# A change to a kernel

A Trainium2 kernel in raw Bass. Each change is traced through the code before it is run; then its result is given, and at the end why.

## The inputs

From the reference program:

~~~python
D_MODEL = 2048
BATCH = 1
SEQ = 1024
DEPTH = 1
DEC_BATCH = 8
DEC_SEQ = 1
PAST_LEN = 1024
PAGE_SIZE = 128
N_META = 16
POOL_WINDOWS = (2, 4, 8, 16)
N_POOL_GROUPS = len(POOL_WINDOWS)
POOL_W = D_MODEL // 2
POOL_GROUP = POOL_W // N_POOL_GROUPS
POOL_PAD = max(POOL_WINDOWS) - 1
ATTN_W = D_MODEL // 2
HEAD_DIM = 128
N_HEADS = ATTN_W // HEAD_DIM
N_KV_HEADS = 2
GQA_GROUP = N_HEADS // N_KV_HEADS
N_IDX_HEADS = 16
IDX_DIM = 64
TOPK_MAX = 256
Q_BLOCK = 128
D_MIX = POOL_W + ATTN_W
SPLIT_WIDTHS = (POOL_W, POOL_W, N_HEADS * HEAD_DIM, N_KV_HEADS * HEAD_DIM, N_KV_HEADS * HEAD_DIM,
                ATTN_W, N_IDX_HEADS * IDX_DIM, IDX_DIM, N_IDX_HEADS)
D_IN_PROJ = sum(SPLIT_WIDTHS)
RMS_EPS = 1e-6
kernel_name = 'hymba_pool_dsa_alibi_step'
_drawn_inputs = setup_inputs
def setup_inputs(seed: int = 0) -> dict:
    key = jax.random.key(seed)
    ks = jax.random.split(key, 14)
    n_pages = PAST_LEN // PAGE_SIZE
    n_used = DEC_BATCH * n_pages
    n_phys = n_used + max(1, n_used // 4)
    nrm = jax.random.normal
    page_table = jax.random.permutation(ks[0], n_phys)[:n_used].reshape(DEC_BATCH, n_pages).astype(jnp.int32)
    return {
        'x_prompt': nrm(ks[1], (BATCH, SEQ, D_MODEL), jnp.float32),
        'x_sample': nrm(ks[2], (DEC_BATCH, DEC_SEQ, D_MODEL), jnp.float32),
        'cache_k': nrm(ks[3], (DEPTH, n_phys, PAGE_SIZE, N_KV_HEADS, HEAD_DIM), jnp.float32),
        'cache_v': nrm(ks[4], (DEPTH, n_phys, PAGE_SIZE, N_KV_HEADS, HEAD_DIM), jnp.float32),
        'cache_idx_k': nrm(ks[5], (DEPTH, n_phys, PAGE_SIZE, IDX_DIM), jnp.float32),
        'state_pool': nrm(ks[6], (DEPTH, DEC_BATCH, POOL_PAD, POOL_W), jnp.float32),
        'page_table': page_table,
        'meta_tokens': nrm(ks[7], (N_META, D_MODEL), jnp.float32),
        'norm_g': 1.0 + 0.1 * nrm(ks[8], (DEPTH, D_MODEL), jnp.float32),
        'w_in': nrm(ks[9], (DEPTH, D_MODEL, D_IN_PROJ), jnp.float32) * D_MODEL ** -0.5,
        'w_pool': nrm(ks[10], (DEPTH, N_POOL_GROUPS, POOL_GROUP, POOL_GROUP), jnp.float32) * POOL_GROUP ** -0.5,
        'pool_scale': 1.0 + 0.1 * nrm(ks[11], (DEPTH, POOL_W), jnp.float32),
        'w_out': nrm(ks[12], (DEPTH, D_MIX, D_MODEL), jnp.float32) * D_MIX ** -0.5,
        'final_norm_g': 1.0 + 0.1 * nrm(ks[13], (D_MODEL,), jnp.float32),
    }
def setup_inputs(seed=0):
    import zlib
    import numpy as np
    out = dict(_drawn_inputs(seed))
    spreads = {}
    factors = {}
    for name, (base, spread) in spreads.items():
        noise = np.random.default_rng([zlib.crc32(name.encode()), seed]).standard_normal(out[name].shape)
        drawn = base * np.exp(spread * noise) if base else spread * noise
        out[name] = jnp.asarray(drawn.astype(out[name].dtype))
    for name, factor in factors.items():
        out[name] = (out[name] * factor).astype(out[name].dtype)
    return out
~~~

## The kernel

This version passes the check below. Parts that the changes do not touch are left out, as marked.

~~~python
from contextlib import ExitStack
import concourse.bass as bass
import numpy as np
from concourse import mybir
F32 = mybir.dt.float32
F32R = mybir.dt.float32r
I32 = mybir.dt.int32
ALU = mybir.AluOpType
ACT = mybir.ActivationFunctionType
AX = mybir.AxisListType
D = 2048
META, SEQ, NSAMP = 16, 1024, 8
# ... lines 13 to 17 left out
HEADS, KVH, HD = 8, 2, 128
IH, ID = 16, 64
PAST, PAGE, NPAGES = 1024, 128, 8
# ... lines 21 to 23 left out
C_U, C_ZP, C_Q, C_K, C_V, C_ZA, C_QI, C_KI, C_WI = np.cumsum(
    [0, POOLW, POOLW, HEADS * HD, KVH * HD, KVH * HD, HEADS * HD, IH * ID, ID]).tolist()
# ... lines 26 to 34 left out
BANK = 512
# ... lines 36 to 39 left out
NPROB = 3
# ... lines 41 to 49 left out
def banks(width):
    return [(c, min(BANK, width - c)) for c in range(0, width, BANK)]
# ... lines 52 to 54 left out
def constants():
# ... lines 56 to 61 left out
    c[32:40, K_TQ + NTILE - 1] = -PAST
# ... lines 63 to 72 left out
def build(nc, io):
# ... lines 74 to 87 left out
    with ExitStack() as top:
        def sem(name):
            return top.enter_context(nc.semaphore(name))
        def sb(name, shape, dt=F32, ctx=top):
            return ctx.enter_context(nc.sbuf_tensor(name, shape, dt))
        ps = top.enter_context(nc.psum_tensor("ps", [128, 8, BANK], F32))
        psf = ps[:, :, :].rearrange("p b c -> p (b c)")
        cst = sb("cst", [128, K_S])
        ident = cst[:, K_ID:K_ID + 128]
        pages = sb("pages", [1, NSAMP * NPAGES], I32)
        with ExitStack() as c1:
            wslot = sb("wslot", [128, 4, NPAGES, KVH * HD], F32, c1)
        wraw = sb("wraw", [128, 4, HALF, 128])
        whi = sb("whi", [128, 2, HALF, 128], F32R)
        wlo = sb("wlo", [128, 2, HALF, 128], F32R)
        with ExitStack() as c1:
# ... lines 104 to 109 stand in the diff
            qin = sb("qin", [128, 2, HEADS, 128], F32, c1)
            qh = sb("qh", [128, 2, HEADS, 128], F32R, c1)
            ql = sb("ql", [128, 2, HEADS, 128], F32R, c1)
            slot = sb("slot", [128, 2, NPAGES, KVH * HD], F32, c1)
            with ExitStack() as c2:
                prob = sb("prob", [128, NPROB, 4, L], F32, c2)
# ... lines 116 to 126 stand in the diff
        with ExitStack() as c1:
            late = sb("late", [128, 2 * KT, T], F32, c1)
        ahi = sb("ahi", [128, KT, T], F32R)
        alo = sb("alo", [128, KT, T], F32R)
        with ExitStack() as c1:
            xt = sb("xt", [128, 3, D], F32, c1)
# ... lines 133 to 138 left out
        with ExitStack() as c1:
            with ExitStack() as c2:
                fh6 = sb("fh6", [128, 6, D], F32, c2)
            with ExitStack() as c2:
                orow = sb("orow", [128, 4, T], F32, c2)
            with ExitStack() as c2:
                under = sb("under", [128, 6 * D], F32, c2)
                fst = sb("fst", [128, 10, NTILE], F32, c2)
        score = sb("score", [128, sum(keys_of(i) for i in TOPK_TILES)])
        m8 = sb("m8", [128, len(TOPK_TILES), 8])
        with ExitStack() as c1:
# ... lines 150 to 153 left out
            with ExitStack() as c2:
                rsc = sb("rsc", [128, PAST + 1], F32, c2)
                ikt = sb("ikt", [128, PAST + 1], F32, c2)
            khi = sb("khi", [128, L], F32R, c1)
            klo = sb("klo", [128, L], F32R, c1)
            with ExitStack() as c2:
                qst = sb("qst", [128, 2, IH // 2, 128], F32R, c2)
                qraw = sb("qraw", [128, IH // 2, 128], F32, c2)
                relub = sb("relub", [128, L], F32, c2)
            with ExitStack() as c2:
                qbd = sb("qbd", [128, 4, 128], F32, c2)
                iload1 = sb("iload1", [128, NPAGES, 2, ID], F32, c2)
                beside = sb("beside", [128, 4, 128], F32, c2)
                iload0 = sb("iload0", [128, NPAGES, 2, ID], F32, c2)
        with ExitStack() as c1:
# ... lines 169 to 171 left out
            pw = sb("pw", [128, 2, GROUP], F32, c1)
            pu = sb("pu", [128, 2, T], F32, c1)
            pt = sb("pt", [128, 2, T], F32, c1)
            with ExitStack() as c2:
                pz = sb("pz", [128, 2, T], F32, c2)
            ulast = sb("ulast", [128, POOLW // 128, PAD + NSAMP], F32, c1)
# ... lines 178 to 185 stand in the diff
            qsamp = sb("qsamp", [128, HEADS, NSAMP], F32, c1)
            zsamp = sb("zsamp", [128, HEADS, NSAMP], F32, c1)
            ast = sb("ast", [128, 3, NPROB, 4], F32, c1)
            sst64 = sb("sst64", [64, 3], F32, c1)
            osamp = sb("osamp", [128, HEADS, NSAMP], F32, c1)
            vtail = sb("vtail", [128, KVH, T - 128 * (NTILE - 1)], F32, c1)
            with ExitStack() as c2:
                kin = sb("kin", [128, KVH, T], F32, c2)
            with ExitStack() as c2:
                vnew = sb("vnew", [1, NSAMP * KVH * HD], F32, c2)
        dead = late[:, :, 0:BANK]
# ... lines 197 to 203 left out
        S = {}
        for name in ("cst_in", "g_in", "x_in0", "x_in1", "x_in2", "x_sq", "x_rms", "x_sqrt", "x_scaled", "x_scaled_rest",
                     "x_turned", "a_hi", "a_lo", "w_in0", "w_in1", "w_in2", "w_in3", "w_hi", "w_lo", "w_used",
                     "evac", "stored0", "stored1", "small", "pages_in", "state_in", "ul_in", "ul_turned", "ul_kept", "ul_out", "st_summed", "st_kept", "psg_kept",
                     "p_in", "p_mixed", "p_mm", "p_scaled", "p_gated", "p_stored", "pool_step",
                     "spos_in", "kin_in", "vin_in", "aq_in0", "aq_in1", "az_in0", "az_in1",
                     "kvtok_kept0", "kvtok_kept1", "kv_out", "kv_turned", "gated", "o_stored0", "o_stored1",
                     "pv_mm", "vnew_in", "sv_used", "so_copied", "so_turned", "ck_in0", "ck_in1", "cv_in0", "cv_in1", "cv0_in4",
                     "cv0_in5", "cv0_in6", "cv0_in7", "cv1_in4", "cv1_in5", "cv1_in6", "cv1_in7",
                     "sgated", "os_stored", "o_in0", "o_in1", "o_in2", "o_in3", "o_hi", "o_lo",
# ... lines 214 to 220 stand in the diff
                     "ik0_in0", "ik0_in1", "ik1_in0", "ik1_in1", "ik_turned", "ik_copied", "qb_ready", "slogits", "srelu", "ssum", "ssum_kept",
                     "wcol_in", "ikn_in", "maxed", "taken", "outs"):
            S[name] = sem(name)
        block = top.enter_context(nc.Block())
        B_MAIN = 1 + NQI
        B_OUT = B_MAIN + NMAIN
# ... lines 227 to 247 left out
        def load_block(q, n, src, width=128, i=None, guard=True):
            for s in range(2):
                load_half(q, n, s, src, width, 0 if i is None else i, guard)
        def split_hi(act, n, s, width=128, i=None, first=False):
            p = pair(n)
            add1, add4 = (0, 0) if i is None else (i, 4 * i)
# ... lines 254 to 257 left out
            nc.scalar.activation(hi[:, s, :, 0:width], wraw[:, 2 * p + s, :, 0:width],
                                 ACT.Copy).then_inc(S["w_hi"], 1)
        def split_lo(dve, n, s, width=128, i=None):
            p = pair(n)
            add = 0 if i is None else 4 * i
            dve.wait_ge(S["w_hi"], 2 * n + s + 1 + add)
            hi, lo = (whi, wlo) if n else (khi0, klo0)
            nc.vector.tensor_tensor(lo[:, s, :, 0:width], wraw[:, 2 * p + s, :, 0:width],
                                    hi[:, s, :, 0:width].bitcast(F32), ALU.subtract).then_inc(S["w_lo"], 1)
        def project(pe, n, width=128, i=None, first=False):
            add2, add4 = (0, 0) if i is None else (2 * i, 4 * i)
# ... lines 269 to 277 left out
        def step(n, a, width=128, chunks=None):
            s, k = divmod(a, HALF)
            hi, lo = (whi, wlo) if n else (khi0, klo0)
            for w, parts in ((hi, (ahi, alo)), (lo, (ahi,))):
                for m in parts:
                    for c in range(len(chunks_of(n))) if chunks is None else chunks:
                        t0, tn = chunks_of(n)[c]
                        last = nc.tensor.matmul(ps[0:width, 3 * pair(n) + c, 0:tn], w[:, s, k, 0:width],
                                                m[:, a, t0:t0 + tn],
                                                start=(a == 0 and w is hi and m is ahi),
                                                stop=(a == KT - 1 and w is lo))
# ... lines 289 to 338 left out
        def step_dve(dve, n, a):
            if weights_at(n, a) is not None:
                split_lo(dve, n + 1, weights_at(n, a))
        def logit_column(u, w):
            return 1536 if u % 2 == 0 else 3072 - (w - 2 * BANK if w > 2 * BANK else 0)
        def relu_of(u):
            return relua if u % 2 == 0 else relub
        def load_index_keys(q, j, half):
# ... lines 347 to 352 left out
            first = half * NPAGES // 2
            for b in range(2):
                for k, page in enumerate(page_ids(q, 2 * j + b, first, NPAGES // 2)):
# ... lines 356 to 360 left out
        def final_rows(t):
            if t < 6:
                return fh6[:, t, :].rearrange("p (s c) -> p s c", c=BANK)
# ... lines 364 to 370 left out
        def load_pages(q, src, dst, b, half, arrived):
            first = half * NPAGES // 2
            for k, page in enumerate(page_ids(q, b, first, NPAGES // 2)):
                q.dma_start(dst[:, first + k, :], src[0, bass.ds(page, 1), :, :, :].rearrange("o s d e -> (o s) (d e)")
                            ).then_inc(S[arrived], 16)
        def load_keys(q, b, half):
            if b == 6:
                q.wait_ge(S["p_turned"], blocks_to(len(AUNITS)))
                q.wait_ge(S[f"ck_in{half}"], 8 * 6 * NPAGES)
            load_pages(q, ck, key_slot(b), b, half, f"ck_in{half}")
        def load_values(q, b, half):
            if b >= 4:
                q.wait_ge(S["sk_turned"], KVH * (b + 1))
# ... lines 384 to 389 left out
        def evacuate(act, n, width=128, i=None, func=None, first=False, stored=True, scale=1.0):
            p = parity(n)
            add1, add4 = (0, 0) if i is None else (i, 4 * i)
# ... lines 393 to 395 left out
            f = func or ACT.Copy
# ... lines 397 to 405 left out
        def store_block(act, n, dst, width=128, i=None):
            p = parity(n)
            add2 = 0 if i is None else 2 * i
# ... lines 409 to 411 left out
        ATILES = [8, 7, 6, 5, 4, 3, 2, 1, 0]
        AUNITS = [(i, g) for i in ATILES for g in range(KVH)]
        NHEAD = 4 * len(AUNITS)
        LAG = 7
        def back_blocks(k):
            if k < LAG or k >= NHEAD + LAG:
                return []
            v, r = divmod(k - LAG, 4)
            return [(v, j) for j in quarter(AUNITS[v][0], r)]
        def qbuf(u):
            return (u // KVH) % 2
# ... lines 423 to 429 stand in the diff
            return 7 if u % 2 == 0 else 2
        def blocks_to(u):
            return sum(i + 1 for i, _ in AUNITS[:u])
        def dist_of(i):
            if i in SOFF:
                return score_of(i)
            return dist01[:, 128 * (i * (i + 1) // 2):128 * (i * (i + 1) // 2) + keys_of(i)]
        def page_ids(q, b, first=0, count=NPAGES):
            at = b * NPAGES + first
# ... lines 439 to 442 left out
        def _(sp):
# ... lines 444 to 488 left out
            for what, *x in indexer_order():
                if what == "head" and x[0] % (IH // 2) == 0 and x[0] // (IH // 2) + 1 < len(QUNITS):
                    load_query(x[0] // (IH // 2) + 1)
                if what == "step" and weights_at(*x) is not None and x[0] + 2 < B_MAIN + NX:
# ... lines 493 to 496 left out
            def load_new_keys(j):
                if j:
                    sp.wait_ge(S["slogits"], j)
                with nc.allow_non_contiguous_dma(reason="one new key"):
                    for b in range(2):
                        sp.dma_start(ikt[64 * b:64 * b + 64, PAST:PAST + 1],
# ... lines 503 to 571 left out
            for u, (i, g) in enumerate(AUNITS):
# ... lines 573 to 583 left out
                if u == len(AUNITS) - 2:
                    sp.wait_ge(S["p_turned"], blocks_to(len(AUNITS)))
# ... lines 586 to 600 left out
            for k in range(4, KT):
                if k == POOLW // 128:
# ... lines 603 to 607 left out
                    for p in range(2):
                        sp.wait_ge(S[f"o_stored{p}"], 16 * len(AUNITS[p::2]))
# ... lines 610 to 647 left out
        def _(act):
            def turned_hi(i):
                for q in range(4):
                    act.wait_ge(S["x_turned"], 4 * i + q + 1)
                    c = cols_of(i)
                    nc.scalar.activation(ahi[:, 4 * q:4 * q + 4, 128 * i:128 * i + c],
                                         ps[:, TBANKS[q], :].rearrange("p (k t) -> p k t", k=4)[:, :, 0:c],
                                         ACT.Copy).then_inc(S["a_hi"], 1)
# ... lines 656 to 685 left out
            nc.scalar.activation(khi[:, :], relub[:, :], ACT.Copy).then_inc(S["ki_hi"], 1)
            def query_hi(n):
# ... lines 688 to 692 left out
                nc.scalar.activation(qst[:, n % 2, :, 0:c], qraw[:, :, 0:c], ACT.Copy).then_inc(S["q_hi"], 1)
            query_hi(0)
            act.wait_ge(S["ki_lo"], 1)
            for what, *x in indexer_order():
# ... lines 697 to 709 left out
                nc.scalar.activation(relu_of(u)[0:rows, 0:w], psf[0:rows, o:o + w], ACT.Relu).then_inc(S["relu_done"], 1)
            for what, *x in samples_order():
                if what == "step":
                    step_act(act, *x)
                if what == "turn":
# ... lines 715 to 718 left out
                    nc.scalar.activation(ikt[:, 0:PAST], psf[:, 3072:3072 + PAST], ACT.Copy).then_inc(S["ik_copied"], 1)
# ... lines 720 to 733 left out
            nc.scalar.activation(ulrow[:, :], psf[0:PAD + NSAMP, 3072:4096], ACT.Copy).then_inc(S["ul_kept"], 1)
            act.wait_ge(S["st_summed"], 1)
            nc.scalar.activation(sst[:, :, :], psf[:, 3072:3072 + 64].rearrange("p (c b) -> p c b", b=NSAMP),
                                 ACT.Copy).then_inc(S["st_kept"], 1)
# ... lines 738 to 740 left out
            def pool_group(g, i2, func, first=False, heads=None):
                for q in range(4):
# ... lines 743 to 748 left out
                    if q == 0:
# ... lines 750 to 753 left out
                        nc.scalar.activation(psg[:, :], psc[:, bass.ds(g * 2, 2)], ACT.Copy).then_inc(S["psg_kept"], 1)
# ... lines 755 to 768 left out
            pool_group(0, 0, ACT.Copy, first=True, heads=0)
            with act.Fori(1, 2) as g:
                pool_group(g, g * 2, ACT.Copy, heads=4)
            with act.Fori(2, groups - 1) as g:
                pool_group(g, g * 2, ACT.Copy)
# ... lines 774 to 806 left out
            nc.scalar.activation(akh[:, :, :], kin[:, :, 0:L], ACT.Copy).then_inc(S["ak_hi"], 1)
            def query_parts(s):
# ... lines 809 to 812 left out
                nc.scalar.activation(qh[:, s % 2, :, 0:c], qin[:, s % 2, :, 0:c], ACT.Copy).then_inc(S["aq_hi"], 1)
            query_parts(0)
            nc.scalar.activation(knew[:, :, :], kin[:, :, L:T], ACT.Copy).then_inc(S["knew_kept"], 1)
            for i in range(0, NTILE, 2):
                n = cols_of(i)
                act.wait_ge(S["kv_turned"], i + 1)
                nc.scalar.activation(kvtok[0:n, i, :], ps[0:n, i % 6, :], ACT.Copy).then_inc(S["kvtok_kept0"], 1)
            t = 0
            for k in range(NHEAD + LAG):
                for v, j in back_blocks(k):
                    i = AUNITS[v][0]
                    act.wait_ge(S["p_turned"], t + 1)
# ... lines 825 to 828 left out
                    nc.scalar.activation(pts[0:kn, t % 2, 0:w], ps[0:kn, 5 + t % 2, 0:w], ACT.Copy
# ... lines 830 to 833 left out
                if 1 <= k <= NHEAD:
                    u, r = divmod(k - 1, 4)
                    n, w = rows_of(AUNITS[u][0]), keys_of(AUNITS[u][0])
                    act.wait_ge(S["amax"], k)
                    x = prob[0:n, u % NPROB, r, 0:w]
                    h = 4 * AUNITS[u][1] + r
                    nc.scalar.activation(x, x, ACT.Exp, bias=ast[0:n, 0, u % NPROB, r:r + 1], scale=slope(h),
                                         accum_out=ast[0:n, 1, u % NPROB, r:r + 1]).then_inc(S["aexp"], 1)
                if k % 2 and 3 <= k < NHEAD + 2:
                    u, r = divmod(k - 2, 4)
                    n, w = rows_of(AUNITS[u][0]), keys_of(AUNITS[u][0])
                    act.wait_ge(S["inverse"], (k - 1) // 2)
                    x = prob[0:n, u % NPROB, r, 0:w]
                    nc.scalar.activation(x, x, ACT.Copy, scale=ast[0:n, 2, u % NPROB, r:r + 1]).then_inc(S["normed1"], 1)
            def operand_hi(k):
                act.wait_ge(S[f"o_in{k % 4}"], 16 * (k // 4 + 1))
                nc.scalar.activation(ohi[:, k, :], orow[:, k % 4, :], ACT.Copy).then_inc(S["o_hi"], 1)
            for m in range(NSAMP * KVH):
                b, g = divmod(m, KVH)
                act.wait_ge(S["sk_turned"], m + 1)
                if m == 0:
# ... lines 855 to 862 stand in the diff
                if m in (8, 10, 12, 14):
                    operand_hi((m - 8) // 2)
            act.wait_ge(S["smax"], 1)
            nc.scalar.activation(sprob[:, :], sprob[:, :], ACT.Exp, bias=sst64[:, 0:1],
                                 scale=cst[0:64, K_SLOPE:K_SLOPE + 1],
                                 accum_out=sst64[:, 1:2]).then_inc(S["sexp"], 1)
            for s in range(2):
                split_hi(act, B_OUT, s)
            act.wait_ge(S["sp_turned"], 1)
            nc.scalar.activation(spt[:, 0:NPAGES, :], ps[:, 3, :].rearrange("p (j r) -> p j r", r=64), ACT.Copy)
            nc.scalar.activation(spt[0:1, NPAGES, :], ps[0:1, 4, 0:64], ACT.Copy).then_inc(S["spt_copied"], 1)
            for j in range(NSAMP // 2):
                act.wait_ge(S["sv_used"], 2 * j + 2)
                nc.scalar.activation(sout[:, j, :], ps[0:HEADS, SAMPLE_BANKS[j], :], ACT.Copy).then_inc(S["so_copied"], 1)
# ... lines 877 to 879 left out
            def out_evacuate(u):
# ... lines 881 to 887 left out
                nc.scalar.activation(to, banks_, ACT.Copy).then_inc(S["evac"], 1)
# ... lines 889 to 936 left out
            nc.scalar.activation(x, x, ACT.Copy, scale=fst[:, 9, t:t + 1]).then_inc(S["f_act"], 1)
# ... lines 938 to 941 left out
        def _(dve):
            tick = [0]
            def chain(ins):
                tick[0] += 1
                ins.then_inc(S["small"], 1)
                dve.wait_ge(S["small"], tick[0])
            dve.wait_ge(S["cst_in"], 16)
            def turned_lo(i):
                for q in range(4):
# ... lines 951 to 953 left out
                    nc.vector.tensor_tensor(alo[:, 4 * q:4 * q + 4, out],
                                            ps[:, TBANKS[q], :].rearrange("p (k t) -> p k t", k=4)[:, :, 0:c],
                                            ahi[:, 4 * q:4 * q + 4, out].bitcast(F32),
                                            ALU.subtract).then_inc(S["a_lo"], 1)
# ... lines 958 to 995 left out
            nc.vector.tensor_tensor(klo[:, :], relub[:, :], khi[:, :].bitcast(F32),
                                    ALU.subtract).then_inc(S["ki_lo"], 1)
            def query_lo(n):
# ... lines 999 to 1003 left out
                nc.vector.tensor_tensor(qst[64:128, n % 2, :, 0:c], qraw[64:128, :, 0:c],
                                        qst[64:128, n % 2, :, 0:c].bitcast(F32), ALU.subtract).then_inc(S["q_lo"], 1)
            query_lo(0)
            dve.wait_ge(S["score_init"], 1)
            for what, *x in indexer_order():
# ... lines 1009 to 1021 left out
                nc.vector.scalar_tensor_tensor(out=out, in0=relu_of(u)[0:rows, 0:keys_of(i)],
                                               scalar=wsc[0:rows, i, 8 * h + k:8 * h + k + 1], in1=out,
                                               op0=ALU.mult, op1=ALU.add).then_inc(S["scored"], 1)
# ... lines 1025 to 1068 left out
            chain(nc.vector.memset(last8[32:40, PAST + 1:L], NEG_MASK))
# ... lines 1070 to 1087 left out
            for t in TOPK_TILES:
                n = 128 if t < NTILE - 1 else 40
                x = score_of(t)[0:n, :]
                chain(nc.vector.tensor_scalar(x, x, (NEG_TAKEN + NEG_MASK) / 2, NEG_BIAS, ALU.is_gt, ALU.mult))
                chain(nc.vector.scalar_tensor_tensor(out=x, in0=x, scalar=cst[0:n, K_TQ + t:K_TQ + t + 1],
                                                     in1=spos[0:n, 0:keys_of(t)], op0=ALU.add, op1=ALU.add))
            for t in range(FIRST_TOPK):
                nc.vector.tensor_scalar(dist_of(t), spos[:, 0:keys_of(t)], cst[:, K_TQ + t:K_TQ + t + 1], None,
                                        ALU.add).then_inc(S["dist_made"], 1)
            dve.wait_ge(S["ak_hi"], 1)
            nc.vector.tensor_tensor(akl[:, :, :], kin[:, :, 0:L], akh[:, :, :].bitcast(F32),
                                    ALU.subtract).then_inc(S["ak_lo"], 1)
            def query_rest(s):
                dve.wait_ge(S["aq_hi"], s + 1)
                c = cols_of(ATILES[s])
                nc.vector.tensor_tensor(ql[:, s % 2, :, 0:c], qin[:, s % 2, :, 0:c],
                                        qh[:, s % 2, :, 0:c].bitcast(F32), ALU.subtract).then_inc(S["aq_lo"], 1)
# ... lines 1105 to 1111 left out
            dve.wait_ge(S["dist_masked"], FIRST_TOPK)
            def normalize(u, r):
                i, g = AUNITS[u]
                n, w = rows_of(i), keys_of(i)
                dve.wait_ge(S["aexp"], 4 * u + r + 1)
                inverse = nc.vector.reciprocal(ast[0:n, 2, u % NPROB, r:r + 1], ast[0:n, 1, u % NPROB, r:r + 1])
                if r % 2:
                    inverse.then_inc(S["inverse"], 1)
                    return
                chain(inverse)
                x = prob[0:n, u % NPROB, r, 0:w]
                nc.vector.tensor_scalar(x, x, ast[0:n, 2, u % NPROB, r:r + 1], None, ALU.mult).then_inc(S["normed0"], 1)
            def gate(u):
                i, g = AUNITS[u]
                n = rows_of(i)
                if g == 0:
                    dve.wait_ge(S[f"az_in{qbuf(u)}"], 16 * (u // KVH // 2 + 1))
                if u == 0:
                    nc.vector.tensor_copy(zsamp[:, :, :], zin[:, 0, :, TAIL:TAIL + NSAMP])
                dve.wait_ge(S["pv_mm"], blocks_to(u + 1))
                if u >= 2:
                    dve.wait_ge(S[f"o_stored{u % 2}"], 16 * (u // 2))
                nc.vector.tensor_tensor(osb[:, u % 2, :, 0:n],
                                        ps[:, out_bank(u), 0:4 * n].rearrange("p (h t) -> p h t", h=4),
                                        zin[:, qbuf(u), 4 * g:4 * g + 4, 0:n], ALU.mult).then_inc(S["gated"], 1)
            for k in range(NHEAD):
                u, r = divmod(k, 4)
                i, g = AUNITS[u]
                n, w = rows_of(i), keys_of(i)
                dve.wait_ge(S["aqk"], k + 1)
                if u >= NPROB and r == 0:
                    dve.wait_ge(S["p_turned"], blocks_to(u - NPROB + 1))
# ... lines 1144 to 1146 left out
                nc.vector.tensor_tensor_reduce(x, dist_of(i)[0:n, :], psf[0:n, o:o + w], 1.0, NEG_TAKEN, ALU.add,
                                               ALU.max, peak).then_inc(S["abias"], 1)
                dve.wait_ge(S["abias"], k + 1)
                nc.vector.tensor_scalar(peak, peak, -slope(4 * g + r), None, ALU.mult).then_inc(S["amax"], 1)
                if k >= 2:
                    normalize(*divmod(k - 2, 4))
                if g == KVH - 1 and r == 2 and u // KVH + 1 < NTILE:
                    query_rest(u // KVH + 1)
                if r == 0 and u >= 3:
                    gate(u - 3)
            normalize(len(AUNITS) - 1, 2)
# ... lines 1158 to 1181 stand in the diff
                                           ).then_inc(S["smax"], 1)
            dve.wait_ge(S["sexp"], 1)
            chain(nc.vector.reciprocal(sst64[:, 2:3], sst64[:, 1:2]))
            nc.vector.tensor_scalar(sprob[:, :], sprob[:, :], sst64[:, 2:3], None, ALU.mult).then_inc(S["snormed"], 1)
            for s in range(2):
                split_lo(dve, B_OUT, s)
            dve.wait_ge(S["so_turned"], NSAMP // 2)
            for g in range(KVH):
                heads = slice(4 * g, 4 * g + 4)
                turned = ps[:, 6, 0:KVH * HEADS * NSAMP].rearrange("p (b x) -> p b x", b=NSAMP)
                last = nc.vector.tensor_tensor(osamp[:, heads, :].rearrange("p h b -> p b h"),
                                               turned[:, :, HEADS * g + 4 * g:HEADS * g + 4 * g + 4],
                                               zsamp[:, heads, :].rearrange("p h b -> p b h"), ALU.mult)
            last.then_inc(S["sgated"], 1)
            for k in range(4, KT):
                operand_lo(k)
            chain(nc.vector.memset(fst[:, :, :], 0.0))
            def add_residual(u):
                c, n = divmod(u, NOUT)
                dve.wait_ge(S["h_turned"], u + 1)
                if c == 0:
# ... lines 1203 to 1205 left out
                    nc.vector.tensor_tensor(h, psf[:, 3072:3840].rearrange("p (t d) -> p t d", d=128), h, ALU.add
# ... lines 1207 to 1211 left out
                nc.vector.tensor_tensor(dead[:, a:a + 8:4, at], ps[:, bank, 0:256].rearrange("p (t d) -> p t d", d=128),
                                        x[:, 0:2, :], ALU.add)
                r = cols_of(NTILE - 1)
                nc.vector.tensor_tensor(dead[0:r, a + 8, at], ps[0:r, bank, 256:384], x[0:r, 2, :], ALU.add
                                        ).then_inc(S["h_added"], 1)
            def moments(c):
# ... lines 1218 to 1220 left out
                nc.vector.tensor_tensor(col[4], col[0], col[1], ALU.add)
                chain(nc.vector.tensor_tensor(col[5], col[2], col[3], ALU.add))
                chain(nc.vector.tensor_tensor(col[4], col[4], col[5], ALU.add))
                chain(nc.vector.tensor_scalar(col[5], col[4], 1.0 / D, EPS, ALU.mult, ALU.add))
                nc.vector.reciprocal(col[6], col[5]).then_inc(S["f_rms"], 1)
                dve.wait_ge(S["f_sqrt"], c + 1)
                chain(nc.vector.tensor_tensor(col[8], col[7], col[7], ALU.mult))
                chain(nc.vector.tensor_tensor(col[8], col[8], col[5], ALU.mult))
                chain(nc.vector.tensor_scalar(col[8], col[8], -0.5, 1.5, ALU.mult, ALU.add))
# ... lines 1230 to 1233 left out
                else:
                    chain(last)
# ... lines 1236 to 1269 left out
        def _(pe):
# ... lines 1271 to 1344 left out
            for what, *x in samples_order():
                if what == "step":
                    step_among(pe, *x)
                if what == "turn":
                    j = x[0]
                    for half in range(2):
                        pe.wait_ge(S[f"ik{half}_in{j % 2}"], 16 * NPAGES * (j // 2 + 1))
# ... lines 1352 to 1433 left out
            def scores(k):
                u, r = divmod(k, 4)
                i, g = AUNITS[u]
# ... lines 1437 to 1439 left out
                if k >= 2:
                    pe.wait_ge(S["abias"], k - 1)
                o = score_bank(k, w)
                pieces = banks(w) if o % BANK == 0 else [(BANK * b + w % BANK, BANK) for b in range(w // BANK)]
                rest = [x for x in pieces if x[1] < BANK] if w > 2 * BANK else []
                if o % BANK:
                    rest = [(0, w % BANK)]
                for part in ([x for x in pieces if x not in rest], rest):
                    if part is rest and rest and k:
                        pe.wait_ge(S["abias"], k)
                    for q, m in ((qh, akh), (qh, akl), (ql, akh)):
                        for c, cw in part:
                            last = nc.tensor.matmul(psf[0:n, o + c:o + c + cw], q[:, qbuf(u), 4 * g + r, 0:n],
                                                    m[:, g, c:c + cw], start=m is akh and q is qh, stop=q is ql)
                last.then_inc(S["aqk"], 1)
            def weighted(t, v, j):
                i, g = AUNITS[v]
# ... lines 1457 to 1461 left out
                if j == 0 and v == 1:
                    pe.wait_ge(S["abias"], 4 * KVH)
# ... lines 1464 to 1466 left out
            for k in range(NHEAD + LAG):
# ... lines 1468 to 1472 left out
                for v, j in back_blocks(k):
                    i, g = AUNITS[v]
                    n = rows_of(i)
                    kn = min(128, L - 128 * j)
                    if j == 0:
                        pe.wait_ge(S["normed0"], 2 * v + 2)
                        pe.wait_ge(S["normed1"], 2 * v + 2)
# ... lines 1480 to 1484 left out
                    last.then_inc(S["p_turned"], 1)
# ... lines 1486 to 1491 left out
            pe.wait_ge(S["abias"], NHEAD)
            pe.wait_ge(S["pt_copied"], blocks_to(len(AUNITS)))
            for m in range(NSAMP * KVH + 1):
                if m < NSAMP * KVH:
                    b, g = divmod(m, KVH)
                    if g == 0 and b in (0, 6):
                        for half in range(2):
                            pe.wait_ge(S[f"ck_in{half}"], 8 * NPAGES * (6 if b == 0 else NSAMP))
                    if m == 1:
                        pe.wait_ge(S["gated"], len(AUNITS))
                        for c, w in banks(PAST + 1):
                            last = nc.tensor.matmul(psf[0:64, c:c + w], cst[32:40, K_ESEL:K_ESEL + 64],
# ... lines 1504 to 1527 stand in the diff
            nc.tensor.transpose(ps[0:1, 4, 0:64], sprob[:, PAST:PAST + 1], ident[0:64, 0:64]).then_inc(S["sp_turned"], 1)
            pe.wait_ge(S["spt_copied"], 1)
            pe.wait_ge(S["vnew_in"], 16)
            def turn_samples(j):
                pe.wait_ge(S["so_copied"], j + 1)
                for x in range(2 * KVH):
                    o = HEADS * (2 * KVH * j + x)
                    last = nc.tensor.transpose(ps[:, 6, o:o + HEADS], sout[:, j, 128 * x:128 * x + 128],
                                               ident[0:HEADS, 0:HEADS])
                last.then_inc(S["so_turned"], 1)
            for b in range(NSAMP):
                for half in range(2):
                    if b == 0:
                        pe.wait_ge(S[f"cv_in{half}"], 16 * 4 * NPAGES // 2)
                    if b >= 4:
                        pe.wait_ge(S[f"cv{half}_in{b}"], 16 * NPAGES // 2)
                o = HEADS * b
                for k in range(NPAGES):
                    nc.tensor.matmul(sample_out(b), spt[:, k, o:o + HEADS],
                                     value_slot(b)[:, k, :], start=k == 0, stop=False)
                nc.tensor.matmul(sample_out(b), spt[0:1, NPAGES, o:o + HEADS], vnew[0:1, 256 * b:256 * b + 256],
# ... lines 1549 to 1552 left out
            def turn_h(u):
# ... lines 1554 to 1560 left out
                for t in tiles:
                    c = cols_of(t)
                    o = 128 * (t - tiles[0])
                    last = nc.tensor.transpose(psf[0:c, BANK * bank + o:BANK * bank + o + 128],
                                               stage[:, parity(n), o:o + c], ident)
                last.then_inc(S["h_turned"], 1)
            for u in range(UNITS):
                n = B_OUT + u
                pe.wait_ge(S["evac"], before(n) + 1)
                for s in range(2):
# ... lines 1571 to 1573 left out
                    for k in range(HALF):
# ... lines 1575 to 1577 left out
                        for w, x in ((whi, 0), (whi, 1), (wlo, 0)):
                            for c, (t0, tn) in enumerate(OUT_CHUNKS[u // NOUT]):
                                last = nc.tensor.matmul(ps[:, 3 * pair(n) + c, 0:tn], w[:, s, k, :],
                                                        oparts[:, a, x, t0:t0 + tn],
                                                        start=a == 0 and w is whi and x == 0,
                                                        stop=a == KT - 1 and w is wlo)
# ... lines 1584 to 1586 left out
        def _(pool):
            tick = [0]
            def chain(ins):
                tick[0] += 1
                ins.then_inc(S["pool_step"], 1)
                pool.wait_ge(S["pool_step"], tick[0])
            for i in range(NTILE):
# ... lines 1594 to 1599 left out
                chain(nc.gpsimd.tensor_scalar(x, x, nst[0:n, 5, i:i + 1], None, ALU.mult))
# ... lines 1601 to 1645 left out
            for t in range(FIRST_TOPK):
                pool.wait_ge(S["dist_made"], FIRST_TOPK)
                nc.gpsimd.affine_select(out=dist_of(t), in_=dist_of(t), compare_op=ALU.is_ge, fill=NEG_BIAS,
                                        base=128 * t, pattern=[[-1, keys_of(t)]], channel_multiplier=1
                                        ).then_inc(S["dist_masked"], 1)
# ... lines 1651 to 1654 left out
            pool.wait_ge(S["p_turned"], blocks_to(len(AUNITS)))
# ... lines 1656 to 1684 left out
~~~

## The check

Each version is built for the chip and then run in the instruction-level simulator with its race detector on. The run must end, and the outputs must be finite and agree with the reference within bounds. A version can fail by a data race, a semaphore race, a deadlock, NaN or inf, wrong values, a read of memory that it has not written, or a refusal by the build. The simulator fills memory that was never written with NaN and refuses most reads of bytes that still belong to an earlier tile. The race detector takes semaphore waits and drains, with what follows from them, as order. Queue order serves between TensorE's matmuls and transposes, except in the row-tile case below; on another engine it does not order a compute instruction's write after an earlier compute instruction's read, whatever the distance. It also counts as data races, when nothing orders them, two engines on one PSUM bank and 32-partition quadrant, reads included; two matmuls from different row tiles of one tiling mode into one bank and quadrant; and two Pool instructions in which different Q7 cores both read or both write the same 16 partitions, the cores being counted from each operand's start partition. A wait on an engine's compute instruction covers its earlier compute instructions. Most reads of SBUF or PSUM bytes last written under another tensor's name are refused, padding included.

## Change 1, to the kernel above

~~~diff
--- before.py
+++ after.py
@@ -104,6 +104,8 @@
             akh = sb("akh", [128, KVH, L], F32R, c1)
             akl = sb("akl", [128, KVH, L], F32R, c1)
             kvtok = sb("kvtok", [128, NTILE, 2 * KVH * HD], F32, c1)
+            with ExitStack() as c2:
+                qz = sb("qz", [128, NSAMP * KVH, 64], F32, c2)
             pts = sb("pts", [128, 2, BANK], F32, c1)
             with ExitStack() as c2:
                 vslot = sb("vslot", [128, 3, NPAGES, KVH * HD], F32, c2)
@@ -116,11 +118,12 @@
             with ExitStack() as c2:
                 slot67 = sb("slot67", [128, 2, NPAGES, KVH * HD], F32, c2)
                 vslot3 = sb("vslot3", [128, NPAGES, KVH * HD], F32, c2)
-                skt = sb("skt", [128, 2, PAST], F32, c2)
-                qz = sb("qz", [128, NSAMP * KVH, 64], F32, c2)
-                sbias = sb("sbias", [64, PAST + 1], F32, c2)
-                sprob = sb("sprob", [64, PAST + 1], F32, c2)
-                spt = sb("spt", [128, NPAGES + 1, 64], F32, c2)
+                skh = sb("skh", [128, 2, PAST], F32R, c2)
+                skl = sb("skl", [128, 2, PAST], F32R, c2)
+                with ExitStack() as c3:
+                    sout = sb("sout", [HEADS, 4, BANK], F32, c3)
+                qzh = sb("qzh", [128, NSAMP * KVH, 64], F32R, c2)
+                qzl = sb("qzl", [128, NSAMP * KVH, 64], F32R, c2)
         with ExitStack() as c1:
             oparts = sb("oparts", [128, KT, 2, T], F32R, c1)
             ohi, olo = oparts[:, :, 0, :], oparts[:, :, 1, :]
@@ -178,8 +181,12 @@
             ulrow = sb("ulrow", [PAD + NSAMP, POOLW], F32, c1)
             strow = sb("strow", [NSAMP * PAD, POOLW], F32, c1)
         with ExitStack() as c1:
+            with ExitStack() as c2:
+                sprob = sb("sprob", [64, PAST + 1], F32, c2)
             spos = sb("spos", [128, L], F32, c1)
             dist01 = sb("dist01", [128, 3 * 128], F32, c1)
+            with ExitStack() as c2:
+                spt = sb("spt", [128, NPAGES + 1, 64], F32, c2)
             zin = sb("zin", [128, 2, HEADS, 128], F32, c1)
             osb = sb("osb", [128, 2, 4, 128], F32, c1)
             knew = sb("knew", [128, KVH, NSAMP], F32, c1)
@@ -214,7 +221,7 @@
                      "xb_in0", "xb_in1", "h_added", "h_turned", "squared", "fx_in",
                      "fg_in", "hg_made", "f_scale", "f_act", "f_rms", "f_sqrt", "f_done", "y_out0", "y_out1",
                      "ak_hi", "ak_lo", "knew_kept", "aqk", "aq_hi", "aq_lo", "p_turned", "pt_copied", "amax", "aexp",
-                     "abias", "normed0", "normed1", "inverse", "dist_made", "dist_masked", "sk_turned", "sk_copied", "sqk", "smax", "sexp",
+                     "abias", "normed0", "normed1", "inverse", "dist_made", "dist_masked", "sk_turned", "sk_hi", "sk_lo", "qz_hi", "qz_lo", "sqk", "smax", "sexp",
                      "sp_turned", "spt_copied", "qz_made", "sdist", "sbias_made", "snormed",
                      "kiw_turned", "kiw_kept", "kiraw_in", "ki_hi", "ki_lo", "q_in", "q_hi", "q_lo",
                      "logits", "relu_done", "scored", "score_init",
@@ -423,7 +430,6 @@
         def score_bank(k, w):
             return 0 if k % 2 == 0 else 1536 - (w - 2 * BANK if w > 2 * BANK else 0)
         SAMPLE_BANKS = (0, 1, 2, 5)
-        sout = skt[0:HEADS, :, :].rearrange("p a (j c) -> p (a j) c", c=BANK)
         def sample_out(b):
             return ps[0:HEADS, SAMPLE_BANKS[b // 2], 256 * (b % 2):256 * (b % 2) + 256]
         def out_bank(u):
@@ -855,8 +861,11 @@
                     act.wait_ge(S["p_turned"], blocks_to(len(AUNITS)))
                 if m >= 2:
                     act.wait_ge(S["sqk"], m - 1)
-                nc.scalar.activation(skt[:, m % 2, :], psf[:, 2048 + 1024 * (m % 2):3072 + 1024 * (m % 2)],
-                                     ACT.Copy).then_inc(S["sk_copied"], 1)
+                nc.scalar.activation(skh[:, m % 2, :], psf[:, 2048 + 1024 * (m % 2):3072 + 1024 * (m % 2)],
+                                     ACT.Copy).then_inc(S["sk_hi"], 1)
+                if m == 0:
+                    act.wait_ge(S["qz_made"], 1)
+                    nc.scalar.activation(qzh[:, :, :], qz[:, :, :], ACT.Copy).then_inc(S["qz_hi"], 1)
                 if m == 8:
                     act.wait_ge(S["kv_out"], 16 * 6)
                     act.wait_ge(S["vnew_in"], 16)
@@ -1158,24 +1167,35 @@
             normalize(len(AUNITS) - 1, 3)
             gate(len(AUNITS) - 3)
             gate(len(AUNITS) - 2)
-            dve.wait_ge(S["p_turned"], blocks_to(len(AUNITS)))
+            gate(len(AUNITS) - 1)
             chain(nc.vector.memset(qz[:, :, :], 0.0))
             for m in range(NSAMP * KVH):
                 b, g = divmod(m, KVH)
                 x = nc.vector.tensor_copy(qz[:, m, 8 * b + 4 * g:8 * b + 4 * g + 4], qsamp[:, 4 * g:4 * g + 4, b])
             x.then_inc(S["qz_made"], 1)
-            gate(len(AUNITS) - 1)
+            def key_lo(m):
+                dve.wait_ge(S["sk_hi"], m + 1)
+                if m >= 2:
+                    dve.wait_ge(S["sqk"], m - 1)
+                nc.vector.tensor_tensor(skl[:, m % 2, :], psf[:, 2048 + 1024 * (m % 2):3072 + 1024 * (m % 2)],
+                                        skh[:, m % 2, :].bitcast(F32), ALU.subtract).then_inc(S["sk_lo"], 1)
+            dve.wait_ge(S["qz_hi"], 1)
+            nc.vector.tensor_tensor(qzl[:, :, :], qz[:, :, :], qzh[:, :, :].bitcast(F32),
+                                    ALU.subtract).then_inc(S["qz_lo"], 1)
+            key_lo(0)
             dve.wait_ge(S["sdist"], 1)
-            nc.vector.tensor_copy(sbias[:, :], psf[0:64, 0:PAST + 1]).then_inc(S["sbias_made"], 1)
+            nc.vector.tensor_copy(sprob[:, :], psf[0:64, 0:PAST + 1]).then_inc(S["sbias_made"], 1)
             def operand_lo(k):
                 dve.wait_ge(S["o_hi"], k + 1)
                 nc.vector.tensor_tensor(olo[:, k, :], orow[:, k % 4, :], ohi[:, k, :].bitcast(F32),
                                         ALU.subtract).then_inc(S["o_lo"], 1)
-            for k in range(4):
-                operand_lo(k)
+            for m in range(1, NSAMP * KVH):
+                key_lo(m)
+                if m in (9, 11, 13, 15):
+                    operand_lo((m - 9) // 2)
             dve.wait_ge(S["sqk"], NSAMP * KVH)
             dve.wait_ge(S["sbias_made"], 1)
-            chain(nc.vector.tensor_tensor(sprob[:, :], psf[0:64, 0:PAST + 1], sbias[:, :], ALU.add))
+            chain(nc.vector.tensor_tensor(sprob[:, :], psf[0:64, 0:PAST + 1], sprob[:, :], ALU.add))
             chain(nc.vector.tensor_reduce(sst64[:, 0:1], sprob[:, :], AX.X, ALU.max))
             nc.vector.scalar_tensor_tensor(out=sst64[:, 0:1], in0=sst64[:, 0:1], scalar=-1.0,
                                            in1=cst[0:64, K_SLOPE:K_SLOPE + 1], op0=ALU.mult, op1=ALU.mult
@@ -1504,24 +1524,25 @@
                                                     score_of(NTILE - 1)[32:40, c:c + w], start=True, stop=True)
                         last.then_inc(S["sdist"], 1)
                     if m >= 2:
-                        pe.wait_ge(S["sk_copied"], m - 1)
+                        pe.wait_ge(S["sk_lo"], m - 1)
                     for k in range(NPAGES):
                         o = 2048 + 1024 * (m % 2) + 128 * k
                         last = nc.tensor.transpose(psf[:, o:o + 128], key_slot(b)[:, k, 128 * g:128 * g + 128], ident)
                     last.then_inc(S["sk_turned"], 1)
                 if m == 1:
-                    pe.wait_ge(S["qz_made"], 1)
+                    pe.wait_ge(S["qz_lo"], 1)
                     pe.wait_ge(S["sbias_made"], 1)
                     pe.wait_ge(S["knew_kept"], 1)
                 if m:
                     b, g = divmod(m - 1, KVH)
-                    pe.wait_ge(S["sk_copied"], m)
-                    q = qz[:, m - 1, :]
-                    for c, w in banks(PAST):
-                        nc.tensor.matmul(psf[0:64, c:c + w], q, skt[:, (m - 1) % 2, c:c + w], start=m == 1,
-                                         stop=m == NSAMP * KVH)
-                    nc.tensor.matmul(psf[0:64, PAST:PAST + 1], q, knew[:, g, b:b + 1], start=m == 1,
-                                     stop=m == NSAMP * KVH).then_inc(S["sqk"], 1)
+                    first, end = m == 1, m == NSAMP * KVH
+                    nc.tensor.matmul(psf[0:64, PAST:PAST + 1], qz[:, m - 1, :], knew[:, g, b:b + 1], start=first, stop=end)
+                    for q, keys, ready in ((qzh, skh, "sk_hi"), (qzl, skh, "sk_hi"), (qzh, skl, "sk_lo")):
+                        pe.wait_ge(S[ready], m)
+                        for c, w in banks(PAST):
+                            last = nc.tensor.matmul(psf[0:64, c:c + w], q[:, m - 1, :], keys[:, (m - 1) % 2, c:c + w],
+                                                    start=first and q is qzh and keys is skh, stop=end and keys is skl)
+                    last.then_inc(S["sqk"], 1)
             pe.wait_ge(S["snormed"], 1)
             for k in range(NPAGES):
                 nc.tensor.transpose(ps[:, 3, 64 * k:64 * k + 64], sprob[:, 128 * k:128 * k + 128], ident[0:64, 0:64])
~~~

### Trace

1. Hunks in order.
   - `qz` (16*64*4 = 4096 B) moves to a closed stack before `pts`.
   - Under `prob`, `skt/qz/sbias/sprob/spt` become `skh`, `skl`, `sout` (over the next two), `qzh`, `qzl`.
   - `sprob` goes over `spos`, `spt` over `zin`.
   - `sk_copied` is replaced by `sk_hi`, `sk_lo`, `qz_hi`, `qz_lo`. The `sout` view of `skt` goes.
   - ACT writes `skh[m % 2]` from banks 4-5 or 6-7, and `qzh` at m = 0.
   - DVE drops a `p_turned` wait, moves `gate(17)` ahead of the `qz` memset, and adds `qzl` and sixteen `key_lo`. The bias goes into `sprob`, and `operand_lo` is interleaved.
   - PE waits `sk_lo` and `qz_lo`, and issues three F32R products plus one F32 column.

2. Space, with L = 1040 and T = 1048, in bytes from the start of `akh`.
   - `akh` and `akl` take 8320 each and `kvtok` 18432, so `pts` and `qz` both cover 35072-39168.
   - `qin/qh/ql` end at 63744, `slot` at 80128, `prob` at 130048.
   - Inside `prob`: `slot67` to 96512, `vslot3` to 104704, `skh` to 112896, `skl` to 121088, `qzh` to 125184, `qzl` to 129280. `sout` is 121088-129280.
   - Everything ends below 130048, and `late` already needs 32*1048*4 = 134144. `sprob` (4100) fits inside `spos` (4160), and `spt` (2304) inside `zin` (8192). Nothing grows.

3. Does the memset of `qz` hit live `pts`? ACT writes `pts`, and PE reads it in the products counted by `pv_mm`. The removed `dve.wait_ge(S["p_turned"], ...)` would not have covered the last of those reads. The moved `gate(len(AUNITS) - 1)` executes `dve.wait_ge(S["pv_mm"], blocks_to(u + 1))` with u = 17, which is every block. Each product follows its copy, so both the reads and the writes of `pts` lie behind the memset.

4. Do the early output operands overwrite `qz`? `oparts` starts where `akh` starts, with 2*1048*4 = 8384 B per k. Operands 0-3 end at 33536, below 35072. Operand 4 covers 33536-41920 and does overlap. In the m loop ACT issues only k = 0..3; the place of ACT's k >= 4 is left out. DVE's k >= 4 is printed after `dve.wait_ge(S["so_turned"], NSAMP // 2)`, and `operand_lo` waits on `o_hi`.

5. Bytes inherited from `prob`. At m = 0 ACT holds `act.wait_ge(S["p_turned"], blocks_to(len(AUNITS)))` before `skh`, and `qzh` follows it. DVE writes `qzl` after `qz_hi` and `skl` after `sk_hi`, so both inherit that order.

6. `sprob` over `spos`. The printed `spos` readers are DVE's. The TOPK ones are chained, and the `dist_of(t)` ones increment `dist_made`, which Pool waits for before the `dist_masked` increments DVE waits on. `tensor_copy(sprob[:, :], ...)` writes all 64 x 1025 elements before the add reads them, under that name. The in-place add has one PSUM input and one SBUF input, which is legal, and `dve.wait_ge(S["sbias_made"], 1)` separates it from the copy.

7. `spt` over `zin`. The last `zin` read is in `gate(17)`. ACT writes `spt` after `sp_turned`, which follows `snormed`, issued later on DVE behind semaphore waits. Slots 0-7 are written on 128 partitions and slot 8 on partition 0. PE reads `spt[0:1, NPAGES, ...]` there, so nothing unwritten is read.

8. `sout` over `qzh/qzl`. ACT writes `sout[:, j, :]` after `sv_used`. Those products follow PE's `snormed` wait, hence `sqk` = 16 and the last use of `qzh/qzl`. Row j is fully written (512 columns) and read as four slices of 128. Later, `oparts` k = 14 and 15 overlap it. Those are attention rows carrying the sample columns, and DVE makes `osamp` only after `so_turned` = 4. The guard on those loads is left out.

9. Key loop, by hand.
   - m = 0: PE transposes into banks 4-5, after `pt_copied` and `abias` are complete. ACT reads them (`sk_hi` = 1) and only then DVE reads them (`sk_lo` = 1).
   - m = 1: PE waits `gated` = 18, freeing banks 2 and 7, then issues the distances into banks 0-2 and transposes into 6-7.
   - m = 2: PE waits `sk_lo` >= 1, so both readers of banks 4-5 have finished.
   - m = 9: PE waits `sk_lo` >= 8, covering `key_lo(7)`.
   - m = 15: `sk_lo` >= 14.

   Could ACT and DVE meet in one bank? ACT for m+2 needs `sk_turned` = m+3, whose transposes waited for `sk_lo` = m+1. They cannot.

10. SBUF reuse in that loop. ACT rewrites `skh[m % 2]` after `sqk` >= m-1, so the products on keys m-2 are done. DVE's read of that `skh` also precedes it, through `sk_lo` and `sk_turned`. `key_lo` holds `dve.wait_ge(S["sqk"], m - 1)` before rewriting `skl`. The products for m-1 wait `sk_hi` >= m, then `sk_lo` >= m, the exact counts.

11. Is there a cycle at the start? ACT m = 0 waits `qz_made`. DVE reaches it after its gates, which need earlier PE work, `zin` loads and stores. DVE then waits `qz_hi`, runs `key_lo(0)`, and waits `sdist`. PE issues `sdist` at m = 1 before it waits `qz_lo` and `sbias_made`. In the middle, `operand_lo(0)` comes after `key_lo(9)` and needs `operand_hi(0)`, which ACT runs at m = 8. The last pair is 15 and 14. Reloads of `orow` from k = 4 may wait on `o_lo`, but the transposes do not need those reloads, and b = 6, 7 are gated by `p_turned`. No loop forms.

12. Accumulation. Column 1024 lies alone in bank 2 and gets `start=first` once, from a matmul with F32 on both sides. Banks 0 and 1 each get `start` only for `qzh` with `skh` at m = 1. The other two products have it false, so no partial sum is cleared. By the Trainium skill's account of PSUM, a starting matmul clears bits across the whole bank on the written quadrants; here each bank holds one group. hi*hi + lo*hi + hi*lo is the formula `scores` uses, so the omitted term is small. F32R operands are written as F32R by ACT Copy and DVE subtract, and M = 64 with N = 512 fits one bank.

13. Later PSUM users. Banks 3 and 4 take the probability transposes after `snormed`. Bank 4 was last read by `key_lo(14)`, which DVE issued before operations that it waited on. Banks 5 and 6 follow the same order. The final read of banks 0-2 waits `sqk` = 16, and TensorE matmuls complete in program order, so the F32 column is included.

14. Weighing. No fault is found in the printed lines. The riskiest new access is the memset of `qz` over `pts`, closed by the `pv_mm` wait inside the moved gate. Next is the double read of banks 4-7, closed by `sk_hi` and PE's `sk_lo`. What remains is the left-out guards on loads over the new homes of `qz`, `sprob` and `sout`. The forecast is a pass.

Verdict before the run: it passes the check (chance of passing: 85 in 100).

### Result

The version passed the check. It also gave the right result on a Trainium2 chip.

## Why change 1 passed

A near version failed with a data race:

~~~text
RaceCondition: Single-core race (core 0)
WRITE(vslot) without proper synchronization with prior op READ(qz) which is DVE instruction #1184, but this WRITE is only synchronized with DVE instructions through #1165. The current op is SDMA packets on HWDGE queue of SP (qSPDynamicHW) engines 0,1,2,3,4,5,6,7,8,9,10,11,12,13,14,15 (#279 on engine 0).
Prior Instruction I-5571 : DVE TensorTensor wait:S[qz_hi]>=1 out=[dt.float32r@qzl_set:[[1024, 128], [1, 1024]]] in=[dt.float32@qz_set:[[1024, 128], [1, 1024]], dt.float32@qzh_set:[[1024, 128], [1, 1024]]] op=AluOpType.subtract  update:S[qz_lo]++1
[cut]
~~~

From that version to this one:

~~~diff
--- before.py
+++ after.py
@@ -105,11 +105,9 @@
             akl = sb("akl", [128, KVH, L], F32R, c1)
             kvtok = sb("kvtok", [128, NTILE, 2 * KVH * HD], F32, c1)
+            with ExitStack() as c2:
+                qz = sb("qz", [128, NSAMP * KVH, 64], F32, c2)
             pts = sb("pts", [128, 2, BANK], F32, c1)
             with ExitStack() as c2:
                 vslot = sb("vslot", [128, 3, NPAGES, KVH * HD], F32, c2)
-            with ExitStack() as c2:
-                spt = sb("spt", [128, NPAGES + 1, 64], F32, c2)
-                sout = sb("sout", [HEADS, 4, BANK], F32, c2)
-                qz = sb("qz", [128, NSAMP * KVH, 64], F32, c2)
             qin = sb("qin", [128, 2, HEADS, 128], F32, c1)
             qh = sb("qh", [128, 2, HEADS, 128], F32R, c1)
@@ -123,4 +121,6 @@
                 skh = sb("skh", [128, 2, PAST], F32R, c2)
                 skl = sb("skl", [128, 2, PAST], F32R, c2)
+                with ExitStack() as c3:
+                    sout = sb("sout", [HEADS, 4, BANK], F32, c3)
                 qzh = sb("qzh", [128, NSAMP * KVH, 64], F32R, c2)
                 qzl = sb("qzl", [128, NSAMP * KVH, 64], F32R, c2)
@@ -186,4 +186,6 @@
             spos = sb("spos", [128, L], F32, c1)
             dist01 = sb("dist01", [128, 3 * 128], F32, c1)
+            with ExitStack() as c2:
+                spt = sb("spt", [128, NPAGES + 1, 64], F32, c2)
             zin = sb("zin", [128, 2, HEADS, 128], F32, c1)
             osb = sb("osb", [128, 2, 4, 128], F32, c1)
@@ -1166,5 +1168,5 @@
             gate(len(AUNITS) - 3)
             gate(len(AUNITS) - 2)
-            dve.wait_ge(S["p_turned"], blocks_to(len(AUNITS)))
+            gate(len(AUNITS) - 1)
             chain(nc.vector.memset(qz[:, :, :], 0.0))
             for m in range(NSAMP * KVH):
@@ -1172,5 +1174,4 @@
                 x = nc.vector.tensor_copy(qz[:, m, 8 * b + 4 * g:8 * b + 4 * g + 4], qsamp[:, 4 * g:4 * g + 4, b])
             x.then_inc(S["qz_made"], 1)
-            gate(len(AUNITS) - 1)
             def key_lo(m):
                 dve.wait_ge(S["sk_hi"], m + 1)
~~~

The easiest place to break was the scratch home of `qz`, which is read on DVE after the sample key path has started. In the near version `spt`, `sout` and `qz` shared the start of `vslot`. By recount `vslot` covers bytes 39168-63744 from the start of `akh`, and `qz` covered 49664-53760, inside its second value slot.

The message names that pair: SP's DMA `WRITE(vslot)` against the DVE subtract that reads `qz` to make `qzl`. That read is DVE #1184, and the load was ordered only after DVE #1165. The guard of that load is left out.

Here `qz` lies over `pts`, at 35072-39168, and ends where `vslot` begins, so a load into `vslot` cannot touch it. The new neighbour in time is `pts`. `gate(len(AUNITS) - 1)` now stands before the memset, and its `dve.wait_ge(S["pv_mm"], blocks_to(u + 1))` covers every product that read `pts`. The near version's `p_turned` wait reaches only PE's last transpose and would not cover the product that PE issues after it; that mix was not run.

The deciding rule comes from the check and its message: a DMA's write over bytes that a compute instruction reads earlier needs a wait or an explicit drain, with what follows from them, that reaches the last read.

The trace in hindsight. The forecast was right. Step 3 decided the `pts` side, with the `pv_mm` wait in the moved gate. Step 2 held the other half, `qz` at 35072-39168, but no step placed `vslot` at 39168-63744 or asked about value loads. The risk that the near run exposed was therefore closed by numbers on the page, not by a stated reason. 

Steps 4 and 8 rested partly on left-out guards, for `oparts` k = 4 over `qz` and k = 14 and 15 over `sout`. Step 14 kept a doubt on loads over `qz`, `sprob` and `sout`. The simulator pass settles these for the checker; the chip run shows a right result there.

To carry over. When a scratch tensor moves into a shared stack region and gains a later reader, compute its byte range against every tensor there, DMA load targets included, and check that a wait before each overwrite reaches that last read.
